# A change to a kernel

A Trainium2 kernel in Tile. Each change is traced through the code before it is run; then its result is given, and at the end why.

## The inputs

From the reference program:

~~~python
D_MODEL = 1024
BATCH = 1
SEQ = 512
DEPTH = 1
CHUNK = 64
CONV_CH = D_MODEL
CONV_K = 31
D_INNER = 2 * D_MODEL
HEAD_DIM = 64
N_HEADS = D_INNER // HEAD_DIM
N_GROUPS = 8
HEADS_PER_GROUP = N_HEADS // N_GROUPS
D_STATE = 128
SSM_CONV_K = 4
XBC_CH = D_INNER + 2 * N_GROUPS * D_STATE
FFN_HIDDEN = ((8 * D_MODEL // 3 + 255) // 256) * 256
RMS_EPS = 1e-6
LN_EPS = 1e-5
OFF_Z = 2 * CONV_CH
OFF_XBC = OFF_Z + D_INNER
OFF_DT = OFF_XBC + XBC_CH
OFF_GATE = OFF_DT + N_HEADS
IN_COLS = OFF_GATE + 2 * D_MODEL
kernel_name = "hybrid_conformer_ssd_block"
_drawn_inputs = setup_inputs
def setup_inputs(seed: int = 0) -> dict:
    key = jax.random.key(seed)
    ks = jax.random.split(key, 24)
    f32 = jnp.float32
    def nrm(k, shape, scale):
        return jax.random.normal(k, shape, f32) * scale
    def gain(k, n):
        return 1.0 + 0.05 * jax.random.normal(k, (DEPTH, n), f32)
    u = jax.random.uniform(ks[13], (DEPTH, N_HEADS), f32)
    dt0 = jnp.exp(u * (math.log(0.1) - math.log(1e-3)) + math.log(1e-3))
    dt_bias = dt0 + jnp.log(-jnp.expm1(-dt0))
    a_log = jnp.log(jax.random.uniform(ks[14], (DEPTH, N_HEADS), f32, 1.0, 16.0))
    return {
        "x": nrm(ks[0], (BATCH, SEQ, D_MODEL), 1.0),
        "mix_pre_g": gain(ks[1], D_MODEL),
        "w_in": nrm(ks[2], (DEPTH, D_MODEL, IN_COLS), D_MODEL ** -0.5),
        "gate_b": nrm(ks[3], (DEPTH, 2 * D_MODEL), 0.02),
        "glu_b": nrm(ks[4], (DEPTH, 2 * CONV_CH), 0.02),
        "conv_dw_w": nrm(ks[5], (DEPTH, CONV_K, CONV_CH), CONV_K ** -0.5),
        "conv_dw_b": nrm(ks[6], (DEPTH, CONV_CH), 0.02),
        "conv_ln_g": gain(ks[7], CONV_CH),
        "conv_ln_b": nrm(ks[8], (DEPTH, CONV_CH), 0.02),
        "conv_pw_w": nrm(ks[9], (DEPTH, CONV_CH, D_MODEL), CONV_CH ** -0.5),
        "conv_pw_b": nrm(ks[10], (DEPTH, D_MODEL), 0.02),
        "ssm_conv_w": nrm(ks[11], (DEPTH, SSM_CONV_K, XBC_CH), SSM_CONV_K ** -0.5),
        "ssm_conv_b": nrm(ks[12], (DEPTH, XBC_CH), 0.02),
        "dt_bias": dt_bias,
        "a_log": a_log,
        "d_skip": 1.0 + 0.1 * jax.random.normal(ks[15], (DEPTH, N_HEADS), f32),
        "ssm_norm_g": gain(ks[16], D_INNER),
        "ssm_out_w": nrm(ks[17], (DEPTH, D_INNER, D_MODEL), D_INNER ** -0.5),
        "w_out": nrm(ks[18], (DEPTH, D_MODEL, D_MODEL), D_MODEL ** -0.5),
        "mix_post_g": gain(ks[19], D_MODEL),
        "ffn_pre_g": gain(ks[20], D_MODEL),
        "w_gate_up": nrm(ks[21], (DEPTH, D_MODEL, 2 * FFN_HIDDEN), D_MODEL ** -0.5),
        "w_down": nrm(ks[22], (DEPTH, FFN_HIDDEN, D_MODEL), FFN_HIDDEN ** -0.5),
        "ffn_post_g": gain(ks[23], D_MODEL),
    }
def setup_inputs(seed=0):
    import zlib
    import numpy as np
    out = dict(_drawn_inputs(seed))
    spreads = {}
    factors = {'gate_b': 8.0,
     'glu_b': 5.604,
     'conv_dw_b': 3.211,
     'conv_ln_b': 6.83,
     'conv_pw_b': 4.181,
     'ssm_conv_b': 2.961}
    for name, (base, spread) in spreads.items():
        noise = np.random.default_rng([zlib.crc32(name.encode()), seed]).standard_normal(out[name].shape)
        drawn = base * np.exp(spread * noise) if base else spread * noise
        out[name] = jnp.asarray(drawn.astype(out[name].dtype))
    for name, factor in factors.items():
        out[name] = (out[name] * factor).astype(out[name].dtype)
    return out
~~~

## The kernel

This version passes the check below. Parts that the changes do not touch are left out, as marked.

~~~python
from contextlib import ExitStack
import numpy as np
import concourse.bass as bass
import concourse.tile as tile
from concourse import mybir
from concourse._compat import with_exitstack
from concourse.masks import make_identity, make_upper_triangular
F32 = mybir.dt.float32
F32R = mybir.dt.float32r
BF16 = mybir.dt.bfloat16
AF = mybir.ActivationFunctionType
ALU = mybir.AluOpType
PSUM = bass.MemoryType.PSUM
DRAM = bass.MemoryType.DRAM
PE_Q, ACT_Q, DVE_Q = [getattr(mybir.EngineType, n) for n in ("PE", "Activation", "DVE")]
P = 128
T = 512
NT = T // P
D = 1024
NK = D // P
DI = 2 * D
H = 32
HD = 64
G = 8
HG = H // G
GW = DI // G
KC = 31
KS = 4
FF = 2816
NF = FF // P
RMS_EPS = 1e-6
LN_EPS = 1e-5
OFF_Z = 2 * D
OFF_XBC = OFF_Z + DI
OFF_B = OFF_XBC + DI
OFF_C = OFF_B + G * P
OFF_DT = OFF_C + G * P
OFF_GATE = OFF_DT + H
PRM = [
# ... lines 40 to 52 left out
PRM_OFF = {}
# ... lines 54 to 57 left out
PRM_W = _o
FPG = PRM_OFF["ffn_pre_g"]
RAW_BUFS = 5
W_BUFS = 5
W_AHEAD = 3
NS = 9
EARLY = 3
DT2 = 5
VA_BUFS = 10
WARM = 10
RAW_AHEAD = 3
EARLY_U = 4
DMA_EVERY = 2
DMA_FROM = 8
NPAIR = 8
NCE = 3
NQ = NPAIR // 2
S_AHEAD = 4
R_AHEAD = 8
BLOCKS = ("s11", "s12", "s21", "s22")
TAPS_GLU = 12
TAPS = (6, 14, 18, 20, 20, 20, 20, 20)
TAPS_GATE = 10
TAP_PARTS = ((1, 1, 1, 1, 1), (1, 1, 1, 2, 2))
ORDER = []
# ... lines 83 to 85 left out
for _g in range(G):
    _so = [("so", 2 * _g - 6 + _i) for _i in range(4)] if _g % 2 and _g > 1 else []
    ORDER += [("x", 2 * _g), ("x", 2 * _g + 1), ("B", _g)] + _so[:2] + [("C", _g)] + _so[2:]
    ORDER += [("z", 2 * _g), ("z", 2 * _g + 1)] if _g else []
ORDER += [("gs", _i) for _i in range(5)] + [("so", 2 * G - 4 + _i) for _i in range(4)]
ORDER += [("gs", _i) for _i in range(5, NK)] + [("gc", _i) for _i in range(NK)] + [("pw", _i) for _i in range(NK)]
ORDER += [("wo", _i) for _i in range(NK)]
ORDER += [("gu", 2 * _i) for _i in range(EARLY_U)] + [("gu", 2 * _i + 1) for _i in range(EARLY_U)]
ORDER += [("gu", _i) for _i in range(2 * EARLY_U, 2 * NF)]
ORDER += [("wd", _i) for _i in range(2 * NPAIR, NF)]
W_END = len(ORDER)
ORDER += [(_b, _j) for _b in BLOCKS for _j in range(NQ)]
ISSUE = (
    (PE_Q,
     "0-75 78-80 84-86 90-92 76-77 81-83 87-89 93-95 99-101 105-107 119-121 125-127 108-115 96-98 102-104 116-118 "
     "122-124 128-130 134-136 148-150 154-156 131-133 137-139 151-153 157-159 140-143 184-195 160-171 144-147 196-203 "
     "172-183 204-215 264-275 296-307 216-239 308-319 276-295 320-331 240-263 356-367 332-343 416-427 476-487 344-355 "
     "380-391 404-415 368-379 440-451 428-439 392-403 464-475 500-511 452-463 536-547 488-499 524-535 512-523 548-559 "
     "596-607 584-595 560-571 620-643 608-619 572-583 656-667 644-655 704-715 692-703 668-691 716-739 752-775 800-811 "
     "740-751 776-787 812-814 788-799 815-2035 "),
    (ACT_Q,
     "0-3 5 4 11 6-9 12 10 13-14 64 16-18 15 29 19-20 22 30 21 31-35 41 49 58 37 66 42 36 38 43 27 44-46 39-40 48 50 "
     "23-26 28 71 53-56 51 57 52 47 59-62 68 65 70 63 77 69 67 73 97 88 72 82 75 90 84 74 76 78 83 79 86 92 85 89 81 "
     "87 104 93 98 80 91 99-100 94 103 95 105 108 96 101 106-107 102 109 112 110-111 114 118 116 119 117 115 120-121 "
     "123 125 122 113 127 124 126 128-247 "),
    (DVE_Q,
     "0-4 6-7 5 8-9 51-52 10 13 12 11 14 16 15 21 17 61 19 25 18 20 26-29 53 22 30 54 31 33 48 59 34 64 35 23 36-37 32 "
     "69 40-41 39 42 44 24 45 70 74 47 43 46 49 71 50 38 56 55 57 72 58 62 78 60 67 66 63 83 68 65 79 76 80 109 81 86 "
     "73 75 82 84 99 88 77 89 87 85 101 90 102 91 103 93 106 95 92 96 104 123 100 94 107 112 108 105 111 113 98 110 "
     "114 97 119 115 118 125 131 116 126 124 127 120 128 117 135 129 136 130 121 132 134 138 122 137 133 142 139 144 "
     "140 143 148-149 145 151 150 146 153 152 147 141 154-326 "),
)
def b3(ap, n):
    return ap.unsqueeze(len(ap.shape)).to_broadcast(list(ap.shape) + [n])
@with_exitstack
def block_kernel(ctx: ExitStack, tc: tile.TileContext, x, xT, prm, hp, gp, w, out):
    nc = tc.nc
    act, dve, pe, pool = nc.scalar, nc.vector, nc.tensor, nc.gpsimd
    cp = ctx.enter_context(tc.tile_pool(name="const", bufs=1))
    wp = ctx.enter_context(tc.tile_pool(name="wts", bufs=1))
    sm = ctx.enter_context(tc.tile_pool(name="small", bufs=1))
    place = ctx.enter_context(tc.tile_pool(name="place", bufs=1))
    place.tile([P, 40], F32, name="place")
    raws, split = {}, {}
    seq = {key: n for n, key in enumerate(ORDER)}
    def w_raw(n):
        if n < W_END and n not in raws:
            raws[n] = wp.tile([P, 1024], F32, tag="raw", bufs=RAW_BUFS, name=f"raw{n}")
            tc.keep_in_program_order(nc.sync.dma_start(raws[n], w[n]))
    def w_part(n, c):
        (hi, lo), src = split[n], raws[n]
        act.copy(hi[:, c], src[:, c])
        if n % DMA_EVERY == DMA_EVERY - 1 and DMA_FROM < n < seq[("gs", 0)]:
            act.activation(lo[:, c], hi[:, c].bitcast(F32), AF.Copy, scale=-1.0)
            pool.dma_start(lo[:, c], w[n][:, c].bitcast(F32R), accum_op=ALU.add)
        else:
            dve.tensor_tensor(out=lo[:, c], in0=src[:, c], in1=hi[:, c].bitcast(F32), op=ALU.subtract)
    def w_split(n, pool_=None, tags=None, bufs=2, parts=1):
        if n in split or n >= W_END:
            return
        for r in range(n, n + RAW_AHEAD):
            w_raw(r)
        tags, bufs = (tags, bufs) if tags else (("whi", "wlo"), W_BUFS)
        split[n] = [(pool_ or wp).tile([P, 1024], F32R, tag=tg, bufs=bufs, name=f"{tg}_{n}") for tg in tags]
        if parts == 1:
            w_part(n, slice(0, 1024))
    def w_get(*key):
        n = seq[key]
        for m in range(n, n + W_AHEAD + 1):
            w_split(m)
        return split[n]
    mark = {}
    def not_before(ins, first):
        edge = mybir.DependencyInfo(mybir.DependencyClass.NoSync, mybir.DependencyReason.DATA)
        tc.add_manual_dep(ins.ins, first.ins.name, edge, reason="spread")
    def pin(last, *engines):
        traced = nc.cur_bb.bb.instructions
        at = next(n for n in reversed(range(len(traced))) if traced[n] is last)
        edge = mybir.DependencyInfo(mybir.DependencyClass.NoSync, mybir.DependencyReason.DATA)
        for e in engines:
            row = [i for i in traced[at + 1 :] if i.engine == e]
            for one, two in zip(row, row[1:]):
                tc.add_manual_dep(two, one.name, edge, reason="order")
        return traced[-1]
    def listed(first, table):
        traced = nc.cur_bb.bb.instructions
        at = next((n for n, i in enumerate(traced) if i is first), -1)
        edge = mybir.DependencyInfo(mybir.DependencyClass.NoSync, mybir.DependencyReason.DATA)
        for e, text in table:
            row = [i for i in traced[at + 1 :] if i.engine == e]
            turns = [r.split("-") for r in text.split()]
            row = [row[n] for r in turns for n in range(int(r[0]), int(r[-1]) + 1)]
            for one, two in zip(row, row[1:]):
                tc.add_manual_dep(two, one.name, edge, reason="order")
        return traced[-1]
    def mm3(ps, lh, ll, rh, rl, start, stop, more=False):
        mark["pe"] = pe.matmul(ps, lh, rh, start=start, stop=False, skip_group_check=more)
        pe.matmul(ps, lh, rl, start=False, stop=False, skip_group_check=more)
        pe.matmul(ps, ll, rh, start=False, stop=stop, skip_group_check=more)
    def power(out_, in_, mul, add, n):
        m = sm.tile([P, n], F32, tag=f"pm{n}", bufs=2, name="pm")
        pool.tensor_scalar(out=m, in0=in_, scalar1=mul, scalar2=add, op0=ALU.mult, op1=ALU.add)
        pool.tensor_tensor(out=out_, in0=m, in1=neg_half[:, :n], op=ALU.pow)
    ident = cp.tile([P, P], F32, name="ident")
    make_identity(nc, ident)
    neg_half = cp.tile([P, 4], F32, name="neg_half")
    pool.memset(neg_half, -0.5)
    prm_t = cp.tile([P, PRM_W], F32, name="prm_t")
    def col(name, i):
        o = PRM_OFF[name] + i
        return prm_t[:, o : o + 1]
    mid = ctx.enter_context(ExitStack())
    mix = ctx.enter_context(ExitStack())
    hp_pool = mix.enter_context(tc.tile_pool(name="hT", bufs=1, side="right"))
    hhi = hp_pool.tile([P, NK, T], F32R, tag="hi", name="hhi")
    hlo = hp_pool.tile([P, NK, T], F32R, tag="lo", name="hlo")
    hp_pool.tile([P, 16], F32, name="h_place")
    def proj(ps, wt, rhs=None):
        wh, wl = wt
        rhi, rlo = rhs or ([hhi[:, k, :] for k in range(NK)], [hlo[:, k, :] for k in range(NK)])
        for k in range(NK):
            c = slice(k * P, (k + 1) * P)
            mm3(ps, wh[:, c], wl[:, c], rhi[k], rlo[k], k == 0, k == NK - 1)
    sp = mid.enter_context(tc.tile_pool(name="mid", bufs=1))
    def va_tile(name):
        return sp.tile([P, T], F32, tag="va", bufs=VA_BUFS, name=name)
    def sg_tile(name):
        return sp.tile([P, T], F32, tag="sg", bufs=5, name=name)
    br = ctx.enter_context(ExitStack())
    ssd = br.enter_context(tc.tile_pool(name="ssd", bufs=1))
    dr = br.enter_context(tc.tile_pool(name="dr", bufs=1, space=DRAM))
    big = ctx.enter_context(tc.tile_pool(name="big", bufs=1, space=PSUM))
    turn = {"aux": [2, 3, 4], "mm": [5, 6, 7]}
    def in_turn(kind, name):
        turn[kind].append(turn[kind].pop(0))
        return big.tile([P, T], F32, tag=f"b{turn[kind][-1]}", name=name)
    def yd_tile(n, name):
        return big.tile([P, T], F32, tag=f"b{n}", name=name)
    def mm_tile(name):
        return in_turn("mm", name)
    def aux_tile(name):
        return in_turn("aux", name)
    def xbc_tile(name):
        return ssd.tile([P, T], F32, tag="xbc", bufs=7, name=name)
    def flat(a):
        return a.rearrange("p a b -> p (a b)")
    def in_order(ins):
        return tc.keep_in_program_order(ins)
    warm = cp.tile([P, 1], F32, name="warm")
    act.copy(warm, neg_half[:, :1])
    ps = aux_tile("warm_ps")
    for _ in range(WARM):
        in_order(pe.matmul(ps[:, :P], ident, ident, start=True, stop=True))
    in_order(nc.sync.dma_start(prm_t[:, :NK], prm[:, :NK]))
    xk = [(xbc_tile if k < 7 else va_tile)(f"xT{k}") for k in range(NK)]
    ehi = [sp.tile([P, T], F32R, tag=f"so{k}", name=f"ehi{k}") for k in range(NK)]
    eL = [ssd.tile([P, 4, T], F32R, tag="L", bufs=2, name=f"elo{k}") for k in range(2)]
    elo = [eL[k // 4][:, k % 4, :] for k in range(NK)]
    halves = [slice(0, 512), slice(512, 1024)]
    for n in range(2):
        raws[n] = wp.tile([P, 1024], F32, tag="raw", bufs=RAW_BUFS, name=f"raw{n}")
    def load(n, c):
        in_order(nc.sync.dma_start(raws[n][:, c], w[n][:, c]))
# ... lines 249 to 256 left out
    hp_t = ssd.tile([P, 3, H], F32, name="hp_t")
    in_order(nc.sync.dma_start(hp_t, hp))
    ones = ssd.tile([P, P], F32, name="ones")
    pool.memset(ones, 1.0)
    ssq = [ssd.tile([P, T], F32, tag=f"xd{n}", name=f"ssq{n}") for n in ("t", "ec")]
    for k in range(NK):
        if k == 0:
            for n in range(2):
                w_split(n, parts=2)
        if k % 4 == 0:
            w_part(0, halves[k // 4])
# ... lines 268 to 281 left out
    rb = sp.tile([P, T], F32, tag="rb", name="rb")
    nrm = sm.tile([P, NT], F32, tag="nrm", name="nrm")
    dgs = []
    def norm_x():
        ps = aux_tile("pss")
        for t in range(NT):
            for n in range(2):
                pe.matmul(ps[:, t : t + 1], ssq[n][:, t * P : (t + 1) * P], ones[:, :1], start=n == 0, stop=n == 1)
        act.copy(nrm, ps[:, :NT])
        power(nrm, nrm, 1.0 / D, RMS_EPS, NT)
        for t in range(NT):
            dgs.append(va_tile(f"dg{t}")[:, :P])
            dve.tensor_scalar(out=dgs[t], in0=ident, scalar1=nrm[:, t : t + 1], scalar2=None, op0=ALU.mult)
    def norm_to_all():
        ps = aux_tile("prb")
        with tc.issue_after(mark["pe"].ins):
            for t in range(NT):
                pe.matmul(ps[:, t * P : (t + 1) * P], ones, dgs[t], start=True, stop=True)
        act.copy(rb, ps)
    def norm_h():
        for k in range(NK):
            hk = va_tile(f"hk{k}")
            dve.scalar_tensor_tensor(out=hk, in0=xk[k], scalar=col("pre_g", k), in1=rb, op0=ALU.mult, op1=ALU.mult)
            act.copy(hhi[:, k, :], hk)
            dve.tensor_tensor(out=hlo[:, k, :], in0=hk, in1=hhi[:, k, :].bitcast(F32), op=ALU.subtract)
    tri = ssd.tile([P, P], F32, name="tri")
    make_upper_triangular(nc, tri, 1.0, diag=True)
    CH = NT * H
    dtt = ssd.tile([P, NT, H], F32, name="dtt")
    nacs = ssd.tile([P, NT, H], F32, name="nacs")
    eacs = ssd.tile([P, NT, H], F32, name="eacs")
    dec = ssd.tile([P, NT, H], F32, name="dec")
    cd = ssd.tile([P, NT, H], F32, name="cd")
    scr = dr.tile([H, NT, P], F32, name="scr")
    scratch = ssd.tile([P, 8, CH], F32, tag="y", bufs=2, name="scratch")
    ta, tb, tcx, td, acs, acsT, te = (scratch[:, i, :].rearrange("p (a b) -> p a b", a=NT) for i in range(7))
    acsT, te = flat(acsT), flat(te)[:, :H]
    def time_steps():
        dve.tensor_scalar(out=tb, in0=ta, scalar1=-1.0, scalar2=None, op0=ALU.mult)
# ... lines 321 to 327 left out
        for n in range(NS - 1, -1, -1):
            dve.scalar_tensor_tensor(
                out=flat(td), in0=flat(td), scalar=2.0 / (2 * n + 1), in1=flat(tcx if n else tb), op0=ALU.add, op1=ALU.mult
            )
        dve.scalar_tensor_tensor(out=flat(dtt), in0=flat(ta), scalar=0.0, in1=flat(td), op0=ALU.max, op1=ALU.add)
        act.activation(te, hp_t[:, 1, :], AF.Exp)
        dve.tensor_scalar(out=te, in0=te, scalar1=-1.0, scalar2=None, op0=ALU.mult)
        dve.tensor_tensor(out=ta, in0=dtt, in1=te.unsqueeze(1).to_broadcast([P, NT, H]), op=ALU.mult)
    def running_sums():
        pcs = aux_tile("pcs")
        pe.matmul(pcs[:, :CH], tri, flat(ta), start=True, stop=True)
        act.copy(flat(acs), pcs[:, :CH])
        pend = aux_tile("pend")
        pe.matmul(pend[:, :CH], ones, flat(ta), start=True, stop=True)
        act.activation(flat(cd), pend[:, :CH], AF.Exp)
        act.activation(flat(eacs), flat(acs), AF.Exp)
        dve.tensor_tensor(out=flat(tb), in0=pend[:, :CH], in1=flat(acs), op=ALU.subtract)
        act.activation(flat(dec), flat(tb), AF.Exp)
        dve.tensor_scalar(out=flat(nacs), in0=flat(acs), scalar1=-1.0, scalar2=None, op0=ALU.mult)
# ... lines 347 to 351 left out
    def make_L(g):
        L = ssd.tile([P, HG, NT, P], F32, tag="L", bufs=2, name=f"L{g}")
# ... lines 354 to 365 left out
    def conv_some(n):
        for _ in range(min(n, len(taps))):
            not_before(taps.pop(0)(), mark["pe"])
    def tap(j, d):
        def go():
            if d == 0:
                va.append(va_tile(f"a{j}"))
                return act.activation(
                    va[j], vs[j], AF.Identity, scale=col("dw_w", j * KC + KC - 1), bias=col("dw_b", j)
                )
            return dve.scalar_tensor_tensor(
                out=va[j][:, d:], in0=vs[j][:, : T - d], scalar=col("dw_w", j * KC + KC - 1 - d),
                in1=va[j][:, d:], op0=ALU.mult, op1=ALU.add,
            )
        return go
    st = {}
    def proj_z0():
        z = ssd.tile([P, NT, GW], F32, tag="z", bufs=1, name="z0")
# ... lines 384 to 394 left out
    def gated(j, pv, pg, early):
        v, sg = va_tile(f"v{j}"), sg_tile(f"sg{j}")
        if early:
            dve.tensor_tensor(out=sg, in0=pg, in1=rb, op=ALU.mult)
            act.activation(sg, sg, AF.Sigmoid, bias=col("glu_b", NK + j))
            dve.tensor_tensor(out=v, in0=pv, in1=rb, op=ALU.mult)
            dve.scalar_tensor_tensor(out=v, in0=v, scalar=col("glu_b", j), in1=sg, op0=ALU.add, op1=ALU.mult)
        else:
            act.activation(sg, pg, AF.Sigmoid, bias=col("glu_b", NK + j))
            dve.scalar_tensor_tensor(out=v, in0=pv, scalar=col("glu_b", j), in1=sg, op0=ALU.add, op1=ALU.mult)
        vs.append(v)
        taps.extend([tap(j, d) for d in range(KC)])
    for j in range(NK):
# ... lines 408 to 410 left out
        if j == DT2:
            running_sums()
            L = {0: make_L(0)}
# ... lines 414 to 440 left out
    def conv4(ps, i, name):
        a = xbc_tile(name)
        act.activation(a, ps, AF.Identity, scale=col("ssm_w", i * KS + KS - 1), bias=col("ssm_b", i))
        for d in range(1, KS):
            dve.scalar_tensor_tensor(
                out=a[:, d:], in0=ps[:, : T - d], scalar=col("ssm_w", i * KS + KS - 1 - d),
                in1=a[:, d:], op0=ALU.mult, op1=ALU.add,
            )
        act.activation(a, a, AF.Silu)
        return a
    def proj_x(g, e):
        ps = mm_tile(f"px{g}_{e}")
        proj(ps, w_get("x", 2 * g + e))
        st.setdefault(g, {})[f"x{e}"] = conv4(ps, 2 * g + e, f"x{g}_{e}")
    def proj_bc(g, n):
        ps = mm_tile(f"p{n}{g}")
        proj(ps, w_get(n, g))
        st[g][n] = conv4(ps, (2 if n == "B" else 3) * G + g, f"{n}{g}")
    def proj_z(g, between):
        z = ssd.tile([P, NT, GW], F32, tag="z", bufs=1, name=f"z{g}")
# ... lines 461 to 474 left out
    def s1(g):
        s = st[g]
        hs = slice(HG * g, HG * (g + 1))
        xdt = ssd.tile([P, NT, HG, HD], F32, tag="xdt", name=f"xdt{g}")
        y = ssd.tile([P, NT, HG, HD], F32, tag="y", bufs=2, name=f"y{g}")
        xdec = ssd.tile([P, NT - 1, HG, HD], F32, tag="xdec", name=f"xdec{g}")
# ... lines 481 to 494 left out
        ps = yd_tile(0, f"pBT{g}")
        for c in range(NT - 1):
            pe.transpose(ps[:, c * P : (c + 1) * P], s["B"][:, c * P : (c + 1) * P], ident)
        BT = ssd.tile([P, NT - 1, P], F32, tag="BT", name=f"BT{g}")
        act.copy(flat(BT), ps[:, : (NT - 1) * P])
        ps = yd_tile(1, f"pcb{g}")
# ... lines 501 to 503 left out
        L = s["L"].rearrange("p h c l -> p h (c l)")
        dve.tensor_tensor(out=L, in0=L, in1=ps.unsqueeze(1).to_broadcast([P, HG, T]), op=ALU.mult)
        s.update(xdt=xdt, y=y, xdec=xdec, BT=BT)
    def s2(g):
        s = st[g]
        hs = slice(HG * g, HG * (g + 1))
        prev = ssd.tile([P, NT - 1, HG, HD], F32, tag="prev", name=f"prev{g}")
        tmp = ssd.tile([P, HG, HD], F32, tag="ptmp", bufs=2, name=f"ptmp{g}")
# ... lines 512 to 526 left out
    def s3(g):
# ... lines 528 to 539 left out
        yo = ssd.tile([P, NT - 1, HG, HD], F32, tag="yo", name=f"yo{g}")
# ... lines 541 to 551 left out
        ss = ssd.tile([P, NT], F32, tag="ss", bufs=2, name=f"ss{g}")
        rs = ssd.tile([P, NT], F32, tag="rs", bufs=2, name=f"rs{g}")
        for c in range(NT):
            jk = ssd.tile([P, GW], F32, tag="jk", name="jk")
# ... lines 556 to 560 left out
    def s4(g):
        s = st[g]
        yz = s["y"].rearrange("p c h d -> p c (h d)")
        if g % 2 == 0:
            ys[g // 2] = [ssd.tile([P, 4, T], F32R, tag=f"y{n}", name=f"y{n}{g}") for n in "hl"]
# ... lines 566 to 576 left out
    def ssm_out(p, quarters):
        yh, yl = ys[p]
        for q in quarters:
            wh, wl = w_get("so", 4 * p + q)
            for i in (2 * q, 2 * q + 1):
                ps = mm_tile(f"pso{p}_{i}")
                for k in range(4):
                    c = slice(k * 256 + (i % 2) * P, k * 256 + (i % 2 + 1) * P)
                    mm3(ps, wh[:, c], wl[:, c], yh[:, k, :], yl[:, k, :], k == 0, k == 3)
                if p == 0:
                    act.copy(so[i], ps)
                else:
                    dve.tensor_tensor(out=so[i], in0=ps, in1=so[i], op=ALU.add)
    so = [sp.tile([P, T], F32, tag=f"so{i}", name=f"so{i}") for i in range(NK)]
    for g in range(G):
        parts = TAP_PARTS[g % 2] if g else (1, 2, 1, 1, 0)
        cuts = [TAPS[g] * sum(parts[:i]) // sum(parts) for i in range(6)]
        proj_x(g, 0)
        conv_some(cuts[1])
# ... lines 596 to 602 left out
        conv_some(cuts[2] - cuts[1])
        if g % 2 and g > 1:
            ssm_out((g - 3) // 2, (0, 1))
        if g:
            s2(g - 1)
        proj_bc(g, "C")
        conv_some(cuts[3] - cuts[2])
        if g % 2 and g > 1:
            ssm_out((g - 3) // 2, (2, 3))
        if g:
# ... lines 613 to 618 left out
    def gate(n, i, out_):
        ps = mm_tile(f"p{n}{i}")
        proj(ps, w_get(n, i))
        act.activation(out_, ps, AF.Sigmoid, bias=col("gate_b", i + (NK if n == "gs" else 0)))
        gates[n, i] = out_
        conv_some(TAPS_GATE)
    def mul_s(i):
        dve.tensor_tensor(out=so[i], in0=so[i], in1=gates["gs", i], op=ALU.mult)
# ... lines 627 to 638 left out
    vp = mid.enter_context(tc.tile_pool(name="vT", bufs=1))
    vhi = vp.tile([P, NK, T], F32R, name="vhi")
    vlo = vp.tile([P, NK, T], F32R, name="vlo")
    gc = vp.tile([P, NK, T], F32, name="gc")
    def ln(t):
        tok = slice(t * P, (t + 1) * P)
        st6 = vp.tile([P, 2, 6], F32, tag="st6", bufs=2, name=f"st6{t}")
        mv = vp.tile([P, 2], F32, tag="mv", bufs=2, name=f"mv{t}")
        rs = vp.tile([P, 1], F32, tag="lrs", bufs=2, name=f"lrs{t}")
        pp = [aux_tile(f"pl{t}_{b}") for b in range(2)]
        for b in range(2):
            for j in range(4):
                pe.transpose(pp[b][:, j * P : (j + 1) * P], va[4 * b + j][:, tok], ident)
            dve.bn_stats(out=st6[:, b, :], in_=pp[b])
        dve.bn_aggr(out=mv, in_=st6)
        power(rs, mv[:, 1:2], 1.0, LN_EPS, 1)
        for b in range(2):
            xn = vp.tile([P, T], F32, tag="xn", bufs=6, name=f"lxn{t}_{b}")
# ... lines 657 to 660 left out
    def ln_back(t):
        tok = slice(t * P, (t + 1) * P)
        for b in range(2):
            xn = lxn[t, b]
            ps = yd_tile(b, f"pv{t}_{b}")
            for j in range(4):
                pe.transpose(ps[:, j * P : (j + 1) * P], xn[:, j * P : (j + 1) * P], ident)
            for j in range(4):
                k = 4 * b + j
                act.activation(
                    va[k][:, tok], ps[:, j * P : (j + 1) * P], AF.Silu, scale=col("ln_g", k), bias=col("ln_b", k)
                )
# ... lines 673 to 675 left out
    for i in range(5, NK):
        gate("gs", i, sg_tile(f"sgs{i}"))
        mul_s(i)
    conv_some(len(taps))
    for i in range(NK):
        gate("gc", i, gc[:, i, :])
# ... lines 682 to 690 left out
    mp = mix.enter_context(tc.tile_pool(name="mp", bufs=1, side="right"))
    M2 = T // 2
    mt = [[mp.tile([P, NK, M2], F32R, tag=f"m{n}{p}", name=f"m{n}{p}") for p in "hl"] for n in range(2)]
    mp.tile([P, 80], F32, name="mp_place")
    wo0 = seq[("wo", 0)]
    for i in range(NK):
# ... lines 697 to 701 left out
        for n in range(2):
            (mh, ml), s_ = mt[n], sg[:, n * M2 : (n + 1) * M2]
            act.copy(mh[:, i, :], s_)
            dve.tensor_tensor(out=ml[:, i, :], in0=s_, in1=mh[:, i, :].bitcast(F32), op=ALU.subtract)
    mid.close()
    dr2 = ctx.enter_context(tc.tile_pool(name="dr2", bufs=1, space=DRAM))
    x2d = dr2.tile([T, D], F32, name="x2d")
    idle, held = list(range(8)), {}
    def bank(name):
        held[name] = idle.pop(0)
        return big.tile([P, T], F32, tag=f"b{held[name]}", name=name)
    def give(*names):
        idle.extend(held.pop(n) for n in names)
    def tm_tiles(key):
        return [[bank(f"tm_{key}_{t}_{n}") for n in range(2)] for t in range(NT)]
    def tm_step(ps, t, k, nk, ah, al, wt, ns=(0, 1)):
        wh, wl = wt
        for n in ns:
            c = slice(n * T, (n + 1) * T)
            mm3(ps[t][n], ah, al, wh[:, c], wl[:, c], k == 0, k == nk - 1)
    def mean_sq(src, pool_, tag, n):
        ss = sm.tile([P, 1], F32, tag=f"ss{n}", bufs=2, name=f"ss{n}_{tag}")
        jk = pool_.tile([P, T], BF16, tag="jk", bufs=1, name=f"jk{n}_{tag}")
        mark["sq"] = act.activation(jk, src, AF.Square, scale=D**-0.5, accum_out=ss)
        return ss
    def factor(ss, tag):
        rs = sm.tile([P, 1], F32, tag="rs1", bufs=2, name=f"rs_{tag}")
        m = sm.tile([P, 1], F32, tag="pm1", bufs=2, name=f"pm_{tag}")
        dve.tensor_scalar(out=m, in0=ss[0], scalar1=ss[1], scalar2=RMS_EPS, op0=ALU.add, op1=ALU.add)
        pool.tensor_tensor(out=rs, in0=m, in1=neg_half[:, :1], op=ALU.pow)
        return rs
    def scale_of(srcs, pool_, tag):
        return factor([mean_sq(srcs[n], pool_, tag, n) for n in range(2)], tag)
    cols2 = [slice(0, T), slice(T, D)]
    h2 = ctx.enter_context(ExitStack())
    h2p = h2.enter_context(tc.tile_pool(name="h2", bufs=1))
    HB = T // 2
    KB = NK // 2
    h2p.tile([P, 48], F32, name="mov_place")
    MOV = ("b11", "b21", "b22", "t1", "t2", "t3", "t4")
    mov = {n: [h2p.tile([P, KB, HB], F32R, name=f"{n}{p}") for p in "hl"] for n in MOV}
    w2 = h2.enter_context(tc.tile_pool(name="w2", bufs=1))
    w2.tile([P, 80], F32, name="w2_place")
    pm = ExitStack()
    pmp = pm.enter_context(tc.tile_pool(name="pm", bufs=2, side="right"))
    gpost0 = pmp.tile([P, D], F32, bufs=1, name="gpost0")
    nc.scalar.dma_start(gpost0, gp[0].partition_broadcast(P))
    forms = {}
    n_alloc = [NK]
    def pair_of_tiles():
        i = n_alloc[0]
        n_alloc[0] += 1
        pool_, tags = (wp, ("whi", "wlo")) if i % 8 in (0, 1, 2, 6, 7) else (w2, ("chi", "clo"))
        return [pool_.tile([P, 1024], F32R, tag=tg, bufs=W_BUFS if pool_ is wp else 3, name=f"{tg}_g{i}") for tg in tags]
    def g_raw(u, i):
        n = seq[("gu", 2 * u + i)]
        for r in range(n, min(n + RAW_AHEAD, seq[("wd", 2 * NPAIR)])):
            w_raw(r)
        return raws[n]
    def halve(names, u, src, room):
        hi, lo = room
        for i, n in enumerate(names):
            c = slice(i * T, (i + 1) * T)
            forms[u, n] = hi[:, c], lo[:, c]
        def upper():
            act.copy(hi, src)
        def lower():
            dve.tensor_tensor(out=lo, in0=src, in1=hi.bitcast(F32), op=ALU.subtract)
        return upper, lower
    def steps_a(u, room=None):
        if u >= NF or (u, "a11") in forms:
            return []
        src = g_raw(u, 0)
        return halve(("a11", "a12"), u, src, room or pair_of_tiles())
    def prep_a(u, room=None):
        for step in steps_a(u, room):
            step()
    def steps_s(u):
        if u >= NF or (u, "s1") in forms:
            return [], [], [], [], []
        ra, rb_ = g_raw(u, 0), g_raw(u, 1)
        (a11, a12), (a21, a22) = [(r[:, :T], r[:, T:]) for r in (ra, rb_)]
        s1_ = w2.tile([P, T], F32, tag="s1", bufs=2, name=f"s1_{u}")
        def total(out_, one, two):
            return lambda: dve.tensor_tensor(out=out_, in0=one, in1=two, op=ALU.add)
        return (
            [total(s1_, a21, a22), total(a21, a11, a21)],
            [total(a11, s1_, a11), total(a12, a11, a12)],
            halve(("s1",), u, s1_, [w2.tile([P, T], F32R, tag=tg, bufs=2, name=f"{tg}_{u}") for tg in ("dhi", "dlo")]),
            halve(("s3", "a22"), u, rb_, pair_of_tiles()),
            halve(("s2", "s4"), u, ra, pair_of_tiles()),
        )
    def run(*steps):
        for step in steps:
            step()
    def prep_s(u):
        one, two, s1, s3, s2 = steps_s(u)
        run(*one, *two, *s2, *s1, *s3)
    def product(ps, u, wn, mn, start):
        wh, wl = forms[u, wn]
        mh, ml = mov[mn]
        for k in range(KB):
            c = slice(k * P, (k + 1) * P)
            mm3(ps, wh[:, c], wl[:, c], mh[:, k], ml[:, k], start and k == 0, k == KB - 1, not start)
    xrs, xgs = {}, {}
    res = {}
    def square_a(t, n):
        if n == 0:
            xr = pmp.tile([P, D], F32, tag="xr", name=f"xr{t}")
            nc.scalar.dma_start(xr, x[t * P : (t + 1) * P, :])
            res[t] = xr, pmp.tile([P, D], F32, tag="mg", bufs=1, name=f"mg{t}"), []
        res[t][2].append(mean_sq(ps[t][n], pmp, f"a{t}", n))
    def gain_a(t, n):
        dve.tensor_tensor(out=res[t][1][:, cols2[n]], in0=ps[t][n], in1=gpost0[:, cols2[n]], op=ALU.mult)
    def factor_a(t):
        xr, mg, ss = res[t]
        res[t] = xr, mg, factor(ss, f"a{t}"), []
    def sum_a(t, n):
        xr, mg, rs, _ = res[t]
        c = cols2[n]
        dve.scalar_tensor_tensor(out=xr[:, c], in0=mg[:, c], scalar=rs, in1=xr[:, c], op0=ALU.mult, op1=ALU.add)
    def square_b(t, n):
        xr, ss = res[t][0], res[t][3]
        ss.append(mean_sq(xr[:, cols2[n]], pmp, f"b{t}", n))
        if n:
            nc.scalar.dma_start(x2d[t * P : (t + 1) * P, :], xr)
    def factor_b(t):
        res[t] = res[t][0], factor(res[t][3], f"b{t}")
    def diagonal(t):
        xr, rs = res[t]
        dg = pmp.tile([P, P], F32, tag="dg", name=f"dg{t}")
        dve.tensor_scalar(out=dg, in0=ident, scalar1=rs, scalar2=None, op0=ALU.mult)
        xrs[t] = xr, dg
    def residual(t):
        for n in range(2):
            square_a(t, n)
        factor_a(t)
        for n in range(2):
            gain_a(t, n)
        for n in range(2):
            sum_a(t, n)
            square_b(t, n)
        factor_b(t)
        diagonal(t)
    pts = {}
    def turned(t):
        xr, dg = xrs[t]
        give(*[f"tm_wo_{t}_{n}" for n in range(2)])
        for n in range(2):
            pt = pts[t, n] = bank(f"ptr{t}_{n}").rearrange("p (k q) -> p k q", k=KB)
            for k in range(KB):
                pe.matmul(pt[:, k, :], xr[:, (KB * n + k) * P : (KB * n + k + 1) * P], dg, start=True, stop=True)
    def gained(t, n):
        tg = dict(tag=f"xg{t}{n}", bufs=1) if t % 2 == 0 else dict(tag=f"xg{n}", bufs=1)
        xg = pmp.tile([P, KB, P], F32, name=f"xg{t}_{n}", **tg)
        xgs.setdefault(t, []).append(xg)
        pt = pts[t, n]
        if n == 0:
            dve.tensor_tensor(out=xg, in0=pt, in1=b3(prm_t[:, FPG + KB * n : FPG + KB * n + KB], P), op=ALU.mult)
        else:
            for k in range(KB):
                act.activation(xg[:, k], pt[:, k], AF.Copy, scale=prm_t[:, FPG + KB + k : FPG + KB + k + 1])
            give(*[f"ptr{t}_{m}" for m in range(2)])
    def halved(name, t, src, sign=1.0):
        tok = slice((t // 2) * P, (t // 2 + 1) * P)
        hi, lo = [m[:, :, tok] for m in mov[name]]
        def upper():
            act.activation(hi, src, AF.Copy, scale=sign)
        def lower():
            if sign > 0:
                dve.tensor_tensor(out=lo, in0=src, in1=hi.bitcast(F32), op=ALU.subtract)
            else:
                dve.scalar_tensor_tensor(
                    out=lo, in0=src, scalar=-1.0, in1=hi.bitcast(F32), op0=ALU.mult, op1=ALU.subtract
                )
        return upper, lower
    def early_tile(t):
        turned(t)
        for n in range(2):
            gained(t, n)
        run(*halved("b11", t, xgs[t][0]), *halved("b21", t, xgs[t][1]))
    def late_forms(t):
        b11, b21 = xgs[t - 1]
        x0, x1 = xgs[t]
        t1, t2 = [pmp.tile([P, KB, P], F32, tag=f"t{i}", bufs=1, name=f"t{i}_{t}") for i in (1, 2)]
        def of(out_, one, two, op):
            return lambda: dve.tensor_tensor(out=out_, in0=one, in1=two, op=op)
        s = {
            "t1": of(t1, b11, x0, ALU.subtract), "t2": of(t2, t1, x1, ALU.add),
            "t3": of(t1, x1, x0, ALU.subtract), "t4": of(t2, t2, b21, ALU.subtract),
        }
# ... lines 893 to 898 left out
    ps = tm_tiles("wo")
    steps = [(t, k) for k in range(4) for t in (0, 2)] + [(t, k) for t in (0, 2) for k in range(4, NK)]
    steps += [(1, k) for k in range(NK)]
    def wo_step(t, k, ns):
        (mh, ml), tok = mt[t // 2], slice(t % 2 * P, (t % 2 + 1) * P)
        tm_step(ps, t, k, NK, mh[:, k, tok], ml[:, k, tok], split[wo0 + k], ns)
    for t, k in steps:
        wo_step(t, k, (0, 1))
        if k == NK - 1 and t != 1:
            residual(t)
        if (t, k) == (1, 1):
            early_tile(0)
        if (t, k) == (1, 5):
            early_tile(2)
    here = nc.cur_bb.bb.instructions[-1]
    X, Y, V = {}, {}, {}
    def x1(u):
        xy = bank(f"xy{u}")
        X[u], Y[u] = xy[:, :HB], xy[:, HB:]
        if u > EARLY_U:
            yv = bank(f"v{u}")
            Y[u], V[u] = yv[:, :HB], yv[:, HB:]
        product(X[u], u, "a11", "b11", True)
    def y1(u):
        product(Y[u], u, "a12", "b21", u in V)
    def first(u):
        x1(u)
        y1(u)
    first_room = [mp.tile([P, 2, 1024], F32R, tag=f"m0{p}", name=f"a01{p}") for p in "hl"]
    def by_load(u):
        hi, lo = [m[:, u] for m in first_room]
        def negated():
            act.activation(lo, hi.bitcast(F32), AF.Copy, scale=-1.0)
            pool.dma_start(lo, w[seq[("gu", 2 * u)]].bitcast(F32R), accum_op=ALU.add)
        return steps_a(u, [hi, lo])[0], negated
# ... lines 934 to 975 left out
    raw4 = mp.tile([P, 2, 1024], F32, tag="m1h", name="raw4")
    room4 = mp.tile([P, 2, 1024], F32R, tag="m1l", name="room4")
    nc.scalar.dma_start(raw4[:, 0], w[seq[("gu", 2 * EARLY_U)]])
    sum_a(3, 0)
    square_b(3, 0)
# ... lines 981 to 987 left out
    diagonal(3)
    a4 = halve(("a11", "a12"), EARLY_U, raw4[:, 0], [room4[:, i] for i in range(2)])
    run(*a4)
    one, two, s1, s3, s2 = steps_s(0)
    run(*one, *two)
    lo["t4"]()
    first(2)
# ... lines 995 to 1019 left out
    fp = ctx.enter_context(tc.tile_pool(name="f", bufs=1, side="right"))
    f32 = fp.tile([P, NF, T], F32, name="f32")
    ce = ctx.enter_context(tc.tile_pool(name="ce", bufs=1, side="right"))
    h2e = ctx.enter_context(tc.tile_pool(name="h2e", bufs=2, side="right"))
    sg = {}
    c1, c2 = slice(0, HB), slice(HB, T)
    def add(to, ps):
        dve.tensor_tensor(out=to, in0=ps, in1=to, op=ALU.add)
    dsts = {}
    def room_of(u):
        f = u // 2
        if u % 2 == 0:
            sg[f] = [h2e.tile([P, T], F32, tag=f"sg{i}", bufs=2, name=f"sg{f}_{i}") for i in range(2)]
        dsts[u] = [f32[:, 2 * f + i, :] for i in range(2)] if u % 2 else sg[f]
    def x1_out(u):
        room_of(u)
        act.copy(dsts[u][0][:, c1], X[u])
    def y1_out(u):
        add(dsts[u][0][:, c1], Y[u])
    def x2(u):
        product(X[u], u, "s2", "t2", False)
    def x2_out(u):
        act.copy(dsts[u][0][:, c2], X[u])
    def v1(u):
        if u not in V:
            V[u] = bank(f"v{u}")[:, :HB]
        product(V[u], u, "s1", "t1", u <= EARLY_U)
    def v1_out(u):
        act.copy(dsts[u][1][:, c2], V[u])
    def x3(u):
        product(X[u], u, "s3", "t3", False)
    def x3_out(u):
        add(dsts[u][1][:, c2], X[u])
    def v2(u):
        product(V[u], u, "s4", "b22", False)
    def v2_out(u):
        add(dsts[u][0][:, c2], V[u])
    def x4(u):
        product(X[u], u, "a22", "t4", False)
        give(f"xy{u}", f"v{u}")
    def last_out(u):
        dst = dsts.pop(u)
# ... lines 1062 to 1073 left out
    def piece_of(b, j):
        return w[seq[(b, j)]]
    def chain_read(j):
        if j < NCE:
            chain[j] = [(ce.tile([P, 1024], F32, name=f"chain{j}"), slice(0, 1024))]
        else:
            chain[j] = [
                (h2e.tile([P, T], F32, tag=f"sg{i}", bufs=2, name=f"chain{j}_{i}"), slice(i * T, (i + 1) * T))
                for i in range(2)
            ]
        for t, c in chain[j]:
            tc.keep_in_program_order(nc.sync.dma_start(t, piece_of("s11", j)[:, c]))
    for u in range(EARLY_U + 1):
        prep_a(u + 1)
        prep_s(u + 1)
# ... lines 1089 to 1101 left out
    here = nc.cur_bb.bb.instructions[-1]
    for u in range(EARLY_U + 1, NF):
        if u == NF - 4:
            for j in range(NCE):
                chain_read(j)
        if u == NF - 1:
            chain_read(NCE)
        prev = u - 1
        a = steps_a(u + 1)
        one, two, s1, s3, s2 = steps_s(u + 1)
        x1(u)
        run(*a[:1], *one)
        if prev > EARLY_U:
            x3(prev)
        x1_out(u)
        if prev > EARLY_U:
            v1_out(prev)
        y1(u)
        run(*s1[:1], *s3[:1], *a[1:])
        if prev > EARLY_U:
            x3_out(prev)
        v2(prev)
        run(*two, *s1[1:])
        y1_out(u)
        run(*s3[1:], *s2[:1])
# ... lines 1127 to 1133 left out
    PRODUCTS = (("p1", "x"), ("p5", "v"), ("p6", "x"), ("p3", "v"), ("p7", "x"), ("p2", "y"), ("p4", "x"))
    jobs = [(p, j) for p, _ in PRODUCTS for j in range(NQ)] + [("d", k) for k in range(2 * NPAIR, NF)]
    w_forms, f_forms, room, read = {}, {}, {}, {}
    def w_room(n):
        if n >= NQ:
            pool_, tags, bufs = ((wp, ("whi", "wlo"), W_BUFS), (room["pf"], ("phi", "plo"), 4))[n % 9 in (0, 2, 4, 6)]
        else:
            pool_, tags, bufs = wp, ("whi", "wlo"), W_BUFS
        return [pool_.tile([P, 1024], F32R, tag=tg, bufs=bufs, name=f"{tg}_s{n}") for tg in tags]
    def f_room(n):
        if room:
            return [room["pf"].tile([P, 1024], F32R, tag=tg, bufs=4, name=f"{tg}{n}") for tg in ("fh", "fl")]
        return pair_of_tiles()
    def raw_read(p, j):
        key = (p, j)
        if key in read or p not in ("p3", "p2"):
            return
        b = {"p3": "s22", "p2": "s21"}[p]
        t = read[key] = wp.tile([P, 1024], F32, tag="raw", bufs=RAW_BUFS, name=f"raw_{p}_{j}")
        tc.keep_in_program_order(nc.scalar.dma_start(t, piece_of(b, j)))
    def chain_add(b, j):
        for t, c in chain[j]:
            pool.dma_start(t, piece_of(b, j)[:, c], accum_op=ALU.add)
# ... lines 1157 to 1218 left out
    pf = ctx.enter_context(tc.tile_pool(name="pf", bufs=1))
    room["pf"] = pf
    gpost1 = pf.tile([P, D], F32, name="gpost1")
    nc.scalar.dma_start(gpost1, gp[1].partition_broadcast(P))
    room["s"] = pf.tile([P, NPAIR, HB], F32, name="s")
    ev = {(n, r): pf.tile([P, T], F32, name=f"ev{n}{r}") for n in ("p1", "p5", "p6") for r in range(2)}
    banks = {}
    def acc(name, r):
        if (name, r) not in banks:
            banks[name, r] = bank(f"s{name}{r}")
            return banks[name, r], True
        return banks[name, r], False
    def step(name, r, lh, ll, rh, rl, stop):
        b_, new = acc(name, r)
        mm3(b_, lh, ll, rh, rl, new, stop, True)
    def prepare(n):
        for m in range(n, min(n + S_AHEAD + 1, len(jobs))):
            f_form(m)
            w_form(m)
        for m in range(n, min(n + R_AHEAD + 1, NQ * len(PRODUCTS))):
            raw_read(*jobs[m])
# ... lines 1240 to 1245 left out
        (fh, fl), (wh, wl) = f_forms[p, j // 2], w_forms[n]
# ... lines 1247 to 1260 left out
    NAME = {(0, 0): "y", (0, 1): "v", (1, 0): "x", (1, 1): "z"}
    def d_step(t, k, n):
        m = len(jobs) - NF + k
        (fh, fl), (wh, wl) = f_forms["d", k // 2], w_forms[m]
        i, r = t % 2, t // 2
        tok, c = slice((2 * i + r) * P, (2 * i + r + 1) * P), slice(n * T, (n + 1) * T)
        step(NAME[i, n], r, fh[:, k % 2, tok], fl[:, k % 2, tok], wh[:, c], wl[:, c], k == NF - 1)
# ... lines 1268 to 1274 left out
    def store(t, mg, rs):
        for n, c in enumerate(cols2):
            dve.scalar_tensor_tensor(
                out=x2[:, t, c], in0=mg[n], scalar=rs, in1=x2[:, t, c], op0=ALU.mult, op1=ALU.add
            )
            (nc.sync if n == 0 else nc.scalar).dma_start(out[t * P : (t + 1) * P, c], x2[:, t, c])
# ... lines 1281 to 1302 left out
def _feature_major(wt, cols):
    return wt[:, cols].reshape(NK, P, -1).transpose(1, 0, 2).reshape(P, -1)
# ... lines 1305 to 1336 left out
    def cols(v):
        return v.reshape(-1, P).T
    taps = inp["conv_dw_w"][0].reshape(KC, NK, P).transpose(2, 1, 0).reshape(P, -1)
    taps4 = inp["ssm_conv_w"][0].reshape(KS, 4 * G, P).transpose(2, 1, 0).reshape(P, -1)
    parts = {
        "pre_g": cols(inp["mix_pre_g"][0]), "glu_b": cols(inp["glu_b"][0]), "gate_b": cols(inp["gate_b"][0]),
        "ffn_pre_g": cols(inp["ffn_pre_g"][0]),
        "dw_b": cols(inp["conv_dw_b"][0]), "ln_g": cols(inp["conv_ln_g"][0]), "ln_b": cols(inp["conv_ln_b"][0]),
        "pw_b": cols(inp["conv_pw_b"][0]), "ssm_b": cols(inp["ssm_conv_b"][0]),
        "norm_g": cols(inp["ssm_norm_g"][0]), "dw_w": taps, "ssm_w": taps4,
# ... lines 1347 to 1356 left out
def kernel(**inputs):
# ... lines 1358 to 1361 left out
    for name, a in _layout({k: np.asarray(v) for k, v in inputs.items()}).items():
        a = np.ascontiguousarray(a)
        arrays[f"in_{name}"] = a
        args.append(nc.dram_tensor(f"in_{name}", a.shape, mybir.dt.from_np(a.dtype), kind="ExternalInput").ap())
    o = nc.dram_tensor("out_0", (T, D), F32, kind="ExternalOutput").ap()
# ... lines 1367 to 1371 left out
~~~

## The check

Each version is built for the chip and then run in the instruction-level simulator with its race detector on. The run must end, and the outputs must be finite and agree with the reference within bounds. A version can fail by a data race, a semaphore race, a deadlock, NaN or inf, wrong values, a read of memory that it has not written, or a refusal by the build. The simulator fills memory that was never written with NaN and refuses most reads of bytes that still belong to an earlier tile. Tile gives a tile its slot at its first write; tiles of one tag take their slots in the order in which the code first writes them, while other ready work may be reordered; a deadlock over slots is found when the kernel is built.

## Change 1, to the kernel above

~~~diff
--- before.py
+++ after.py
@@ -102,7 +102,7 @@
      "172-183 204-215 264-275 296-307 216-239 308-319 276-295 320-331 240-263 356-367 332-343 416-427 476-487 344-355 "
      "380-391 404-415 368-379 440-451 428-439 392-403 464-475 500-511 452-463 536-547 488-499 524-535 512-523 548-559 "
      "596-607 584-595 560-571 620-643 608-619 572-583 656-667 644-655 704-715 692-703 668-691 716-739 752-775 800-811 "
-     "740-751 776-787 812-814 788-799 815-2035 "),
+     "740-751 776-787 812-814 788-799 815-2048 "),
     (ACT_Q,
      "0-3 5 4 11 6-9 12 10 13-14 64 16-18 15 29 19-20 22 30 21 31-35 41 49 58 37 66 42 36 38 43 27 44-46 39-40 48 50 "
      "23-26 28 71 53-56 51 57 52 47 59-62 68 65 70 63 77 69 67 73 97 88 72 82 75 90 84 74 76 78 83 79 86 92 85 89 81 "
@@ -115,6 +115,7 @@
      "114 97 119 115 118 125 131 116 126 124 127 120 128 117 135 129 136 130 121 132 134 138 122 137 133 142 139 144 "
      "140 143 148-149 145 151 150 146 153 152 147 141 154-326 "),
 )
+LEAD = ("wide", (0, 128, 256), "wide", (0, 64, 256), "wide", (0, 192, 256), "wide", "turn", "wide", "four", "wide", (0, 64, 128, 256))
 def b3(ap, n):
     return ap.unsqueeze(len(ap.shape)).to_broadcast(list(ap.shape) + [n])
 @with_exitstack
@@ -797,11 +798,17 @@
     def prep_s(u):
         one, two, s1, s3, s2 = steps_s(u)
         run(*one, *two, *s2, *s1, *s3)
-    def product(ps, u, wn, mn, start):
+    def product(ps, u, wn, mn, start, parts=()):
         wh, wl = forms[u, wn]
         mh, ml = mov[mn]
         for k in range(KB):
             c = slice(k * P, (k + 1) * P)
+            if parts and k == 0:
+                for one, two in zip(parts, parts[1:]):
+                    pe.matmul(ps[:, one:two], wh[:, c], mh[:, k, one:two], start=start, stop=False, skip_group_check=True)
+                pe.matmul(ps, wh[:, c], ml[:, k], start=False, stop=False, skip_group_check=True)
+                pe.matmul(ps, wl[:, c], mh[:, k], start=False, stop=False, skip_group_check=True)
+                continue
             mm3(ps, wh[:, c], wl[:, c], mh[:, k], ml[:, k], start and k == 0, k == KB - 1, not start)
     xrs, xgs = {}, {}
     res = {}
@@ -918,7 +925,19 @@
         if u > EARLY_U:
             yv = bank(f"v{u}")
             Y[u], V[u] = yv[:, :HB], yv[:, HB:]
-        product(X[u], u, "a11", "b11", True)
+        parts = ()
+        if u > EARLY_U + 2:
+            (wh, _), mh = forms[u, "a11"], mov["b11"][0]
+            lead = LEAD[(u - EARLY_U - 3) % len(LEAD)] if u < EARLY_U + 3 + len(LEAD) else ""
+            if lead == "wide":
+                pe.matmul(xy, wh[:, :P], flat(mh[:, :2]), start=True, stop=True, skip_group_check=True)
+            elif lead == "turn":
+                pe.transpose(xy[:, :P], ident, ident)
+            elif lead == "four":
+                pe.matmul(xy[:, :4], wh[:, :P], mh[:, 0, :4], start=True, stop=True, skip_group_check=True)
+            elif lead:
+                parts = lead
+        product(X[u], u, "a11", "b11", True, parts)
     def y1(u):
         product(Y[u], u, "a12", "b21", u in V)
     def first(u):
~~~

### Trace

**Step 1. The diff, hunk by hunk.**
- `ISSUE`, PE row: the last range goes from `815-2035` to `815-2048`. This adds thirteen rows at the tail; all earlier numbers stay.
- `LEAD`: twelve entries, either words or tuples of column cuts.
- `product`: a new `parts` argument. With parts, the k = 0 hi×hi matmul is cut by columns, each piece with `start=start`, followed by the two full-width corrections.
- `x1`: for `u > EARLY_U + 2`, one extra PE instruction into `xy` (banks `xy{u}`), or `parts` passed to the X product. No pool tag or semaphore changes.

**Step 2. Which u gets what.** `EARLY_U` is 4, so u ≥ 7 is affected, with index u − 7.
- u = 7, 9, 11, 13, 15, 17: wide.
- u = 8: (0,128,256). u = 10: (0,64,256). u = 12: (0,192,256).
- u = 14: turn. u = 16: four. u = 18: (0,64,128,256).
- u = 19 to 21: `lead` is "", so nothing changes.

Added PE instructions: 6 + 1 + 1 for the words, 1 + 1 + 1 + 2 for the cuts, thirteen in all. 2035 + 13 = 2048, so the row length agrees.

**Step 3. Operands of the added instructions.** The wide matmul moves `flat(mh[:, :2])`, 2 × 256 = 512 columns, into `xy` of 512 fp32, exactly one 2 KiB bank. The transpose writes `xy[:, :P]` from fp32 `ident`. `four` writes four columns. `forms[u, "a11"]` and `mov["b11"]` are what the following product reads anyway. Each lead is followed by a product whose first matmul has start set, so its values would be overwritten in X. Y and V for u > 4 live in bank `v{u}`, so the wide write does not hit them. Legal and harmless as data.

**Step 4. Are the unchanged table numbers still naming the same instructions?** `listed` picks `row[n]` by traced position per engine. An instruction inserted at position p moves every later one by one. The question is whether x1(7) lies below 815, where the row is still permuted.

The row's origin can be recovered from its own numbers.
- `steps` begins with 16 pairs for t = 0, 2, each six matmuls: 0-95.
- (1,0) and (1,1) take 96-107. `early_tile(0)` calls `turned`, eight matmuls: 108-115, which the table lists as a block.
- (1,2) to (1,5) take 116-139. `turned(2)` takes 140-147, listed as 140-143 and 144-147. (1,6) and (1,7) take 148-159.

So row 0 is the first wo matmul.

**Step 5. Position of x1(7).** After 160 come the t = 3 wo steps (48), two more `turned` (16; 196-203 is one such block of eight), and the products, 12 matmuls each and 7 per u. Part of that stretch is left out, so the total checks it: 160 + 64 + 22 × 84 = 2072. The old row holds 2036, which is 36 less: three products of the last u. The loop prints x3(prev) and v2(prev), which run one turn late; the third must then be x4, whose call is not printed. With three products deferred, the loop turn for u = 7 begins at 160 + 64 + 7 × 84 − 36 = 776. Twelve-wide blocks at 776, 788, 800 and 812 in the table agree.

Old rows in that turn, following the printed calls `x1(u)`, `x3(prev)`, `y1(u)`, `v2(prev)`:
- x1(7) 776-787, x3(6) 788-799, y1(7) 800-811, v2(6) 812-823.

The old order is `800-811 740-751 776-787 812-814 788-799 815-`: y1(7), a u = 6 turn product, x1(7), the first triple of v2(6), x3(6), the rest. Whole products move and no bank's own writes swap: X[6] is in `xy6`, V[6] in `v6`, and Y[7] in `v7`.

**Step 6. The same numbers after the insertion.** The wide matmul for u = 7 is traced first in that turn, at 776. So:
- wide 776, x1(7) 777-788, x3(6) 789-800, y1(7) 801-812, v2(6) 813-824.

The table was not renumbered there. It now says:
- `800-811`: the last matmul of x3(6), then eleven of y1(7).
- `740-751`, then `776-787`: wide and eleven of x1(7).
- `812-814`: the last of y1(7), two of v2(6).
- `788-799`: the last of x1(7), then the first eleven of x3(6).

So row 800 must come before rows 789 to 799, yet all twelve belong to one product into `X[6]`.

**Step 7. Does that close into a cycle?** `tc.add_manual_dep(two, one.name, edge, reason="order")` adds the edges, so 789 waits through the chain on 800. The tracing also records write-after-write on a tile: 789 to 800 all write the same columns of `xy6`, in traced order, so 800 comes after 799. These TensorE accesses of one bank need only queue order, but that is still an ordering edge. 800 → … → 789 → … → 799 → 800 is a cycle, independent of timing. The scheduler can make neither ready, and the build reports it as a deadlock.

**Step 8. The cut products, apart from that.** For u = 8, the first piece writes columns 0-127 with start, then the second writes 128-255 with start. The Trainium skill's PSUM page states that such a first matmul clears the written bits over the whole 2 KiB bank in the quadrants it writes, not only its own columns. So the bits of 0-127 are clear when `pe.matmul(ps, wh[:, c], ml[:, k], start=False, ...)` follows, and it overwrites them. The k = 0 hi×hi term is lost in columns 0-127 of X[8], one of four leading terms, far beyond rounding. The same happens for u = 10, 12 and 18. This would be finite wrong values, but only in a kernel that gets as far as running.

**Step 9. Other engines.** The ACT and DVE rows gain no instruction, so their numbering holds. No new semaphore is written by hand.

**Step 10. Weighing.** Two faults stand. The shifted row order forms a cycle found during scheduling, before any run. The cleared bits give wrong values if the build were to get through. The cycle rests on a position count, since several lines there are left out, but both ends of the row confirm it. Expected: a deadlock at the build, with wrong values as the runner-up.

Verdict before the run: it deadlocks (chance of passing: 2 in 100).

### Result

The version deadlocked.

~~~text
DeadlockException: Deadlock detected!
Tile raw134_7281 (needed by I-7282, InstDMACopy from kernel.py::135) is waiting for a slot of tag 'raw' of pool 'wts' (bufs=5); all of that tag's slots are held by raw129_7034, raw130_7038, raw131_7156, raw132_7160, raw133_7277.
If the tiles on a line above must be live at the same time, raise bufs= for their tag or give some of them another tag.
  line 1386, in kernel: with tile.TileContext(nc) as tc:
~~~

## Trying a fix

Steps 6 and 7 found this: the stale PE row blocks x3(6). raw134_7281 (I-7282) then gets none of the 5 'raw' slots that raw129_7034 to raw133_7277 hold, likely a consequence of that cycle. Entries from 776 need renumbering; step 8's repeated start also needs mending.

~~~diff
--- before.py
+++ after.py
@@ -102,6 +102,6 @@
      "172-183 204-215 264-275 296-307 216-239 308-319 276-295 320-331 240-263 356-367 332-343 416-427 476-487 344-355 "
      "380-391 404-415 368-379 440-451 428-439 392-403 464-475 500-511 452-463 536-547 488-499 524-535 512-523 548-559 "
-     "596-607 584-595 560-571 620-643 608-619 572-583 656-667 644-655 704-715 692-703 668-691 716-739 752-775 800-811 "
-     "740-751 776-787 812-814 788-799 815-2048 "),
+     "596-607 584-595 560-571 620-643 608-619 572-583 656-667 644-655 704-715 692-703 668-691 716-739 752-775 801-812 "
+     "740-751 776-788 813-815 789-800 816-2048 "),
     (ACT_Q,
      "0-3 5 4 11 6-9 12 10 13-14 64 16-18 15 29 19-20 22 30 21 31-35 41 49 58 37 66 42 36 38 43 27 44-46 39-40 48 50 "
@@ -806,5 +806,6 @@
             if parts and k == 0:
                 for one, two in zip(parts, parts[1:]):
-                    pe.matmul(ps[:, one:two], wh[:, c], mh[:, k, one:two], start=start, stop=False, skip_group_check=True)
+                    first_piece = start and one == parts[0]
+                    pe.matmul(ps[:, one:two], wh[:, c], mh[:, k, one:two], start=first_piece, stop=False, skip_group_check=True)
                 pe.matmul(ps, wh[:, c], ml[:, k], start=False, stop=False, skip_group_check=True)
                 pe.matmul(ps, wl[:, c], mh[:, k], start=False, stop=False, skip_group_check=True)
~~~

The row keeps these products together: y1(7) at 801-812, the lead with x1(7) at 776-788, x3(6) at 789-800, and every number from 0 to 2048 once. Later pieces find their bits cleared by the first and overwrite without clearing again. The risk is that 776 rests partly on left-out lines, and that the group check dislikes a cut opening. Both counts agree, so passing is likely. Chance of passing: 86 in 100.

The patched version stopped with an error in the simulator.

~~~text
RuntimeError: I-7296: start=False matmul into xy8_7290 outside an open accumulation group in that PSUM bank (none started, already stopped, or the data belongs to another group): missing start=True?
~~~

### A second try, on top of the first

The deadlock is gone: the build now finishes, so the renumbered PE row served. The first patch fell short in `product`. The message names I-7296 and tile xy8_7290. If tile v8 took number 7291, u = 8 with cuts (0, 128, 256) gives two pieces and two corrections, I-7292 to I-7295, and I-7296 is likely the first matmul of `mm3` at k = 1. It is the first that is checked: `more` is `not start`, False. The four before it carry `skip_group_check=True`, so the checker saw no group opened. A repair can supply a checked opening over all 256 columns. Opening with the full-width `ml` correction does so; the pieces and last correction then accumulate, checked too. The tuples for u = 10, 12 and 18 share this code.

~~~diff
--- before.py
+++ after.py
@@ -805,9 +805,8 @@
             c = slice(k * P, (k + 1) * P)
             if parts and k == 0:
+                pe.matmul(ps, wh[:, c], ml[:, k], start=start, stop=False)
                 for one, two in zip(parts, parts[1:]):
-                    first_piece = start and one == parts[0]
-                    pe.matmul(ps[:, one:two], wh[:, c], mh[:, k, one:two], start=first_piece, stop=False, skip_group_check=True)
-                pe.matmul(ps, wh[:, c], ml[:, k], start=False, stop=False, skip_group_check=True)
-                pe.matmul(ps, wl[:, c], mh[:, k], start=False, stop=False, skip_group_check=True)
+                    pe.matmul(ps[:, one:two], wh[:, c], mh[:, k, one:two], start=False, stop=False)
+                pe.matmul(ps, wl[:, c], mh[:, k], start=False, stop=False)
                 continue
             mm3(ps, wh[:, c], wl[:, c], mh[:, k], ml[:, k], start and k == 0, k == KB - 1, not start)
~~~

The full-width matmul with start clears the bits once, writes all columns of X and opens the group under the check; each piece then adds its columns once. The number of PE instructions stays the same, so the row still fits. Only the order of additions changes, which is rounding. The remaining risk is that the checker treats a partial-width accumulation as foreign, or that a later fault was hidden; neither looks likely. Chance of passing: 88 in 100.

The patched version passed the check.

The run confirms that the recounted row builds and that the reordered products satisfy the group check and the value bounds; it was not run on a chip. The patch cures the order and the repeated start. It gives up the cut hi×hi pieces as the openers of their groups. Leaving the first piece as a checked opener is untried, so no run shows that the opening has to span all 256 columns. The tile number of v8 was a guess, and the count of 776 leans on left-out lines.

## Why change 1 failed

The rule is in the code: `listed` takes `row[n]` by traced position per engine, so `ISSUE` numbers name positions, not instructions. Before the change nothing was inserted below the last permuted entry, so each number still named its own product.

The runs showed a second rule: a group has to be opened by a start that the check counts before a checked accumulation joins it. The old `mm3` opened each X product at full width. In the first patched version the one start carried `skip_group_check=True`, and the simulator refused what followed. Its single start already cleared the bits once, as step 8 asks, so that refusal concerned the check's record of groups. By the rule of the written bits its sums were already right, so the second patch mends only what the check sees. The loss of step 8 itself, from repeated starts, was mended before any run reached it.

On a chip. The build stops while the instructions are being ordered, so no program exists and nothing reaches a chip.

The trace in hindsight. The forecast was right. Steps 4 to 7 decided it: the position count and the row order that puts 800 before 789. Recounted: 160 + 64 + 22 × 84 = 2072, less 36 is 2036; 224 + 588 − 36 = 776; thirteen additions. One detail of step 5 is false: the table has no twelve-wide block at 812. It lists `812-814`, three rows, and the rest of v2(6) comes only after `788-799`, so not every move there is of a whole product. The blocks at 776, 788 and 800 stand, and the count does not change.

The result alone does not name the PE pair, so x3(6) is likely. The 36 rests on products whose calls are partly unprinted, as the trace said. The tries support the count: with the entries from 776 recounted, the build finished both times.

The second fault, in step 8, was not run by itself. The trace did not foresee that the group check would object to cut pieces opened under `skip_group_check=True`; that showed once the build got through. The pieces of the unpatched change carry the same flag, so the simulator would likely have refused them in the same way, and the wrong values that steps 8 and 10 expect would not have been what it reported. The patched version has one start per product, at full width.

To carry over. When instructions are inserted into a kernel whose issue order is a table of traced positions, find where the first insertion falls. Below the last permuted entry, every number from that position on must be recounted; beyond it, only the row's end changes. When a matmul that opens an accumulation group is cut by columns within one bank, and more is added to those columns afterwards, only the first matmul of the group may carry the start, and, if a later matmul of the group is checked, the check has to see it.
